# A change to a kernel

A Trainium2 kernel in Tile. Each change is traced through the code before it is run; then its result is given, and at the end why.

## The inputs

From the reference program:

~~~python
D_MODEL = 1024
BATCH = 1
SEQ = 256
DEPTH = 2
GRID_W = 64
CTX_LEN = 256
MIX = 256
N_BRANCH = 4
RET_HEADS = 4
RET_HEAD_DIM = MIX // RET_HEADS
CHUNK = 128
POOL_WINDOWS = (2, 4, 8, 16)
POOL_GROUP = MIX // len(POOL_WINDOWS)
FFT_GROUPS = 4
FFT_GROUP_DIM = MIX // FFT_GROUPS
D_FF = -(-8 * D_MODEL // (3 * 256)) * 256
IN_WIDTH = 9 * MIX + N_BRANCH * D_MODEL
ROPE_BASE = 10000.0
EPS = 1e-6
kernel_name = 'hybrid_retention_conv_fourier_pool_dit_block'
_drawn_inputs = setup_inputs
def setup_inputs(seed: int = 0) -> dict:
    key = jax.random.key(seed)
    ks = jax.random.split(key, 16)
    nrm = lambda k, shape, s: jax.random.normal(k, shape, jnp.float32) * s
    base_decay = jnp.asarray(np.log(2.0 ** (5 + np.arange(RET_HEADS)) - 1.0).astype(np.float32))
    return {
        'x': nrm(ks[0], (BATCH, SEQ, D_MODEL), 1.0),
        'c': nrm(ks[1], (BATCH, D_MODEL), 1.0),
        'ctx': nrm(ks[2], (BATCH, CTX_LEN, D_MODEL), 1.0),
        'c_ctx': nrm(ks[3], (D_MODEL,), 1.0),
        'w_mod': nrm(ks[4], (DEPTH, D_MODEL, 6 * D_MODEL), 0.5 * D_MODEL ** -0.5),
        'b_mod': nrm(ks[5], (DEPTH, 6 * D_MODEL), 0.02),
        'norm_g': 1.0 + nrm(ks[6], (DEPTH, 4, D_MODEL), 0.02),
        'w_in': nrm(ks[7], (DEPTH, D_MODEL, IN_WIDTH), D_MODEL ** -0.5),
        'ret_decay': base_decay[None, None, :] + nrm(ks[8], (DEPTH, 2, RET_HEADS), 0.1),
        'conv_w': nrm(ks[9], (DEPTH, 3, MIX), 3 ** -0.5),
        'pool_w': nrm(ks[10], (DEPTH, len(POOL_WINDOWS), POOL_GROUP, POOL_GROUP), POOL_GROUP ** -0.5),
        'pool_scale': 1.0 + nrm(ks[11], (DEPTH, MIX), 0.02),
        'w_branch': nrm(ks[12], (DEPTH, N_BRANCH, MIX, D_MODEL), MIX ** -0.5),
        'w_o': nrm(ks[13], (DEPTH, D_MODEL, D_MODEL), D_MODEL ** -0.5),
        'ffn_w_up': nrm(ks[14], (DEPTH, D_MODEL, 2 * D_FF), D_MODEL ** -0.5),
        'ffn_w_down': nrm(ks[15], (DEPTH, D_FF, D_MODEL), D_FF ** -0.5),
    }
def setup_inputs(seed=0):
    import zlib
    import numpy as np
    out = dict(_drawn_inputs(seed))
    spreads = {}
    factors = {}
    for name, (base, spread) in spreads.items():
        noise = np.random.default_rng([zlib.crc32(name.encode()), seed]).standard_normal(out[name].shape)
        drawn = base * np.exp(spread * noise) if base else spread * noise
        out[name] = __import__('jax').numpy.asarray(drawn.astype(out[name].dtype))
    for name, factor in factors.items():
        out[name] = (out[name] * factor).astype(out[name].dtype)
    return out
~~~

## The kernel

This version passes the check below. Parts that the changes do not touch are left out, as marked.

~~~python
from contextlib import ExitStack
from functools import partial
import concourse.bass as bass
import concourse.tile as tile
from concourse import mybir
from concourse._compat import with_exitstack
F32 = mybir.dt.float32
F32R = mybir.dt.float32r
BF16 = mybir.dt.bfloat16
AF = mybir.ActivationFunctionType
ALU = mybir.AluOpType
AX = mybir.AxisListType
PSUM = bass.MemoryType.PSUM
DRAM = bass.MemoryType.DRAM
P = 128
D = 1024
KC = D // P
SEQ = 256
MIX = 256
HEADS = 4
DH = 64
NBR = 4
DFF = 2816
NF = DFF // P
DEPTH = 2
EPS = 1e-6
LOG2E = 1.4426950408889634
VROW = 528
PIECE = 33
MOD_ORDER = (0, 2, 1, 3, 6, 8, 7, 9, 4, 5, 10, 11)
Q, K, V, G, BG, CG, XV, FU, PU, GATE = 0, 2, 4, 6, 8, 10, 12, 14, 16, 18
KEEP = 4
class Block:
    def __init__(self, src, name, n=1024, split=True, tag=None):
        self.src, self.name, self.n, self.split = src, name, n, split
        self.tag = tag or ("raw" if split else "mraw")
        self.raw = self.hi = self.lo = self.at = None
        self.done = False
class Step:
    def __init__(self, blocks, fn, free=None, tick=True, ahead=2):
        self.blocks, self.fn, self.tick, self.ahead = blocks, fn, tick, ahead
        self.free = blocks if free is None else free
class Weights:
    RAW, RING, SOON = 2, 4, 2
    def __init__(self, nc, raw, ring, steps, start):
        self.nc, self.rawp, self.ring = nc, raw, ring
        self.cutting, self.others = [], []
        for n, st in enumerate(steps):
            for b in st.blocks:
                if b.at is None:
                    b.at = n
                    (self.cutting if b.split else self.others).append(b)
        last = self.others[-1].at + 8
        for i, b in enumerate(self.cutting):
            b.nth = i
            if b.at > last and b.n == 1024 and i % 2:
                b.tag = "mraw"
        self.first = sorted((b for b in self.cutting + self.others if b.at < start), key=lambda b: b.at)
        for i, b in enumerate(self.first):
            b.tag = ("raw", "mraw")[i % 2]
        self.loaded = self.read = self.cut = 0
        self.prior = {"raw": [], "mraw": []}
        self.nth = -1
    def _load(self, b):
        prior = self.prior[b.tag]
        old = prior[-self.RAW] if len(prior) >= self.RAW else None
        if old is not None and not (old.hi is not None if old.split else old.done):
            return False
        n = 1280 if b.tag == "raw" else 1024
        b.raw = self.rawp.tile([P, n], F32, tag=b.tag, name=f"raw_{b.name}")[:, : b.n]
        prior.append(b)
        self.nc.sync.dma_start(b.raw, b.src)
        return True
    def _split(self, b):
        if b.nth >= self.RING and not self.cutting[b.nth - self.RING].done:
            return False
        b.hi = self.ring.tile([P, 1280], F32R, tag="hi", name=f"hi_{b.name}")[:, : b.n]
        b.lo = self.ring.tile([P, 1280], F32R, tag="lo", name=f"lo_{b.name}")[:, : b.n]
        self.nc.scalar.activation(b.hi, b.raw, AF.Copy)
        self.nc.vector.tensor_tensor(b.lo, b.raw, b.hi.bitcast(F32), op=ALU.subtract)
        return True
    def pump(self, step, blocks, ahead):
        if ahead < 0:
            return
# ... lines 85 to 87 left out
        more = True
        while more:
# ... lines 90 to 99 left out
            more = self.split_to(self.nth + ahead) or more
            if not self.first:
                more = self._others(step + self.SOON) or more
        assert all(b.raw is not None and (b.hi is not None or not b.split) for b in blocks)
    def split_to(self, nth):
        more = False
        while self.cut < self.loaded and self.cut <= nth and self._split(self.cutting[self.cut]):
            self.cut, more = self.cut + 1, True
        return more
    def _others(self, step):
        more = False
        while (
            self.read < len(self.others)
            and self.others[self.read].at <= step
            and self._load(self.others[self.read])
        ):
            self.read, more = self.read + 1, True
        return more
@with_exitstack
def kernel_body(ctx: ExitStack, tc: tile.TileContext, a: dict, out: bass.AP):
    ctx.enter_context(tc.manual_schedule())
    nc = tc.nc
    def pool(name, bufs=1, stack=ctx, **kw):
        return stack.enter_context(tc.tile_pool(name=name, bufs=bufs, reuse_waits="tile", **kw))
    cst = pool("cst")
    dram = pool("scr", space=DRAM)
    sm = pool("sm", 4)
    md = pool("md")
    hp = pool("hp")
    rawp = pool("rawp", Weights.RAW)
    ring = pool("ring", Weights.RING)
    ps_a = pool("ps_a", 4, space=PSUM)
    ps_b = pool("ps_b", 3, space=PSUM)
    ps_m = pool("ps_m", 1, space=PSUM)
    banks = {"a": ps_a, "b": ps_b, "m": ps_m}
    def bank(tag, name, shape=None):
        t = banks[tag].tile([P, 512], F32, tag=tag, name=name)
        return t if shape is None else cut(t, shape)
    def cut(t, shape):
        n = 1
        for x in shape:
            n *= x
        t = t[:, :n]
        if len(shape) == 2:
            t = t.rearrange("p (a b) -> p a b", b=shape[1])
        if len(shape) == 3:
            t = t.rearrange("p (a b c) -> p a b c", b=shape[1], c=shape[2])
        return t
    def load(pl, shape, src, name, eng=None, **kw):
        t = pl.tile(shape, F32, name=name, **kw)
        (eng or nc.sync).dma_start(t, src)
        return t
    def split(hi, lo, src):
        nc.scalar.activation(hi, src, AF.Copy)
        nc.vector.tensor_tensor(lo, src, hi.bitcast(F32), op=ALU.subtract)
    def mm3(ps, st, mv, first, last):
        nc.tensor.matmul(ps, lhsT=st[0], rhs=mv[0], start=first, stop=False)
        nc.tensor.matmul(ps, lhsT=st[0], rhs=mv[1], start=False, stop=False)
        nc.tensor.matmul(ps, lhsT=st[1], rhs=mv[0], start=False, stop=last)
    sides = []
    def tick(n=2):
        for g in sides[:n]:
            sides.remove(g)
            if next(g, "end") != "end":
                sides.append(g)
    cin = load(cst, [P, 2, KC], a["c_in"], "cin")
    decp = ExitStack()
    dec = pool("dec", stack=decp, side="right")
    ident = load(cst, [P, P], a["c_ident"], "ident", nc.scalar)
    rd = load(dec, [P, 18], a["ret"], "rd", nc.scalar)
    mhalf = cst.tile([P, 4], F32, name="mhalf")
    nc.vector.memset(mhalf, -0.5)
    two = dec.tile([P, 2 * PIECE], F32, name="two")
    nc.vector.memset(two, 2.0)
    cs = cst.tile([P, KC, 32], F32, name="cs")
    nc.vector.memset(cs, 0.0)
    csig = cst.tile([P, 2, KC], F32, name="csig")
# ... lines 177 to 185 left out
    gscr = dram.tile([DEPTH, P, 512], F32, name="gscr")
    def mod_mm(l, g, k, half, raw):
        if (l, g) not in mods:
            mods[l, g] = bank("m", f"modps{l}{g}")
        ps = mods[l, g]
        for j in range(2):
            q = 2 * half + j
            nc.tensor.matmul(
                ps[32 * q : 32 * q + 32, :],
                lhsT=cs[:, k, :],
                rhs=raw[:, j * 512 : (j + 1) * 512],
                start=(k == 0),
                stop=(k == KC - 1),
            )
    def mod_tiles(l, g):
        return [cst.tile([P, 2, KC], F32, name=f"{n}{l}{g}") for n in ("am", "sh")]
    def mod_cols(l, g, half, tiles, rows):
        pt = bank("b", f"modt{l}{g}{half}", [4, 64])
        hs = slice(64 * half, 64 * half + 64)
# ... lines 205 to 215 left out
    def mod_end(l, g, const):
        if g < 2:
            rows = md.tile([P, 512], F32, tag="rows", name="modrows")
# ... lines 219 to 224 left out
        else:
            rows = md.tile([P, 512], F32, tag="rows", name="grows")
# ... lines 227 to 229 left out
            yield
    def mod_steps(l, g):
        res = []
        for k in range(KC):
            bl = [Block(a["w_mod"][l, g, k, h], f"mod{l}{g}{k}{h}", split=False) for h in range(2)]
            def fn(k=k, bl=bl):
                for h in range(2):
                    mod_mm(l, g, k, h, bl[h].raw)
                if k == KC - 1 and g < 2:
                    end = mod_end(l, g, None)
                    next(end)
                    sides.append(end)
            res.append(Step(bl, fn, tick=False))
        if g == 2:
            const = Block(a["mod_row"][l], f"modrow{l}", split=False)
            res.append(Step([const], lambda: list(mod_end(l, g, const)), tick=False))
        return res
    def gate_row(pl, l, which, s):
        t = pl.tile([P, 2, 512], F32, tag="grow", name=f"grow{l}{which}{s}", bufs=2)
        row = gscr[l, 64 * which + s : 64 * which + s + 1, :]
        nc.sync.dma_start(t, bass.AP(row.tensor, row.offset, [[0, P], [32 * 512, 2], [1, 512]]))
        return t.rearrange("p a b -> p (a b)")
    vscr = [dram.tile([DEPTH * HEADS, VROW], F32, name=f"vscr{i}") for i in range(2)]
    kdec = cst.tile([P, DEPTH, 2, 2, HEADS], F32, name="kdec")
    def decays():
        n = 18
        t = lambda name: dec.tile([P, n], F32, name=name)
        neg, mag, e, den, s, s2, pol, lg = (t(x) for x in ("dneg", "dmag", "de", "dden", "ds", "ds2", "dpol", "dlg"))
        nc.vector.tensor_scalar(neg, rd, -1.0, None, op0=ALU.mult)
        nc.vector.tensor_tensor(mag, neg, rd, op=ALU.min)
        nc.vector.tensor_scalar(mag, mag, LOG2E, None, op0=ALU.mult)
        nc.gpsimd.tensor_tensor(e, two[:, :n], mag, op=ALU.pow)
        yield
        nc.vector.tensor_scalar(den, e, 2.0, None, op0=ALU.add)
        nc.vector.reciprocal(den, den)
        nc.vector.tensor_tensor(s, e, den, op=ALU.mult)
        nc.vector.tensor_tensor(s2, s, s, op=ALU.mult)
        nc.vector.tensor_scalar(pol, s2, 1.0 / 19.0, None, op0=ALU.mult)
        for c in (17, 15, 13, 11, 9, 7, 5, 3):
            nc.vector.scalar_tensor_tensor(pol, pol, 1.0 / c, s2, op0=ALU.add, op1=ALU.mult)
            if c in (15, 5):
                yield
        nc.vector.scalar_tensor_tensor(pol, pol, 1.0, s, op0=ALU.add, op1=ALU.mult)
        nc.vector.tensor_scalar(neg, rd, 0.0, None, op0=ALU.min)
        nc.vector.scalar_tensor_tensor(lg, pol, -2.0, neg, op0=ALU.mult, op1=ALU.add)
        nc.vector.tensor_scalar(lg, lg, LOG2E, None, op0=ALU.mult)
        yield
        y = dec.tile([P, 2 * PIECE], F32, name="dy")
        nc.vector.tensor_scalar(y, e12[:, 0, :], lg[:, 0:1], None, op0=ALU.mult)
        nc.vector.scalar_tensor_tensor(y, e12[:, 1, :], lg[:, 1:2], y, op0=ALU.mult, op1=ALU.add)
        ky = dec.tile([P, DEPTH, 2, 2, HEADS], F32, name="dky")
        for l in range(DEPTH):
            for jt in range(2):
                for d in range(2):
                    c0 = 2 + (l * 2 + d) * HEADS
                    nc.vector.tensor_scalar(
                        ky[:, l, jt, d, :], lg[:, c0 : c0 + HEADS], kexp[:, jt, d : d + 1], None, op0=ALU.mult
                    )
        v = dec.tile([P, 2 * PIECE], F32, name="dv")
        kf = ky.rearrange("p a b c d -> p (a b c d)")
        nc.gpsimd.tensor_tensor(kdec.rearrange("p a b c d -> p (a b c d)"), two[:, :32], kf, op=ALU.pow)
        yield
        nc.gpsimd.tensor_tensor(v, two, y, op=ALU.pow)
        yield
        for i in range(2):
            nc.sync.dma_start(
                vscr[i].rearrange("a (b c) -> (a b) c", c=PIECE), v[:, i * PIECE : (i + 1) * PIECE]
            )
    def square(src, acc):
        junk = sm.tile([P, 512], BF16, tag="junk", name="junk", bufs=1)
        nc.scalar.activation(junk, src, AF.Square, scale=1.0 / 32.0, accum_out=acc)
    def rstd2(ss):
        ms = sm.tile([P, 1], F32, tag="ms", name="ms")
        nc.vector.tensor_scalar(ms, ss[:, 0:1], ss[:, 1:2], EPS, op0=ALU.add, op1=ALU.add)
        r = sm.tile([P, 1], F32, tag="rs", name="rs")
        nc.gpsimd.tensor_tensor(r, ms, mhalf[:, 0:1], op=ALU.pow)
        return r
    def pair(name):
        return sm.tile([P, 2], F32, tag="ss", name=name, bufs=6)
    halves = [slice(0, 512), slice(512, 1024)]
    cuts = []
    def cut_lows():
        while cuts:
            lo, f, hi = cuts.pop(0)
            nc.vector.tensor_tensor(lo, f, hi.bitcast(F32), op=ALU.subtract)
    def modulate(todo, s, am, sh, h, end):
        sl = slice(s * SEQ, (s + 1) * SEQ)
        fs = []
        for n, (k, src) in enumerate(todo):
            f = sm.tile([P, SEQ], F32, tag="hf", name="hf", bufs=4)
            sc, b = am[:, s, k : k + 1], sh[:, s, k : k + 1]
            if n % 2:
                nc.scalar.activation(f, src, AF.Identity, scale=sc, bias=b)
            else:
                nc.vector.tensor_scalar(f, src, sc, b, op0=ALU.mult, op1=ALU.add)
            fs.append(f)
        cut_lows()
        for (k, _), f in zip(todo, fs):
            nc.scalar.activation(h[0][k][:, sl], f, AF.Copy)
            cuts.append((h[1][k][:, sl], f, h[0][k][:, sl]))
        if end:
            cut_lows()
    def new_h(T, name):
        return [
            [hp.tile([P, T], F32R, tag=f"h{x}{k}", name=f"{name}{x}{k}") for k in range(KC)]
            for x in ("hi", "lo")
        ]
    xs = {}
    right = {}
    class Chain:
        def __init__(self, l, which, s, acc, ptag, hnext):
            self.l, self.which, self.s, self.acc, self.ptag, self.hnext = l, which, s, acc, ptag, hnext
            self.ts = (2 * s, 2 * s + 1)
            self.last = l == DEPTH - 1 and which == 1
            self.prod, self.rs, self.grow = {}, {}, None
        def load(self):
            self.grow = gate_row(right["g"], self.l, self.which, self.s)
        def one(self, t):
            acc = self.acc[t]
            self.prod[t] = right["g"].tile([P, 1024], F32, tag="big", name=f"prod{t}")
            ss = pair("ss")
            for n in range(2):
                square(acc[n], ss[:, n : n + 1])
                nc.vector.tensor_tensor(self.prod[t][:, halves[n]], acc[n], self.grow[:, halves[n]], op=ALU.mult)
            self.rs[t] = rstd2(ss)
# ... lines 355 to 367 left out
        def three(self, t):
            if not self.last:
                nc.vector.tensor_scalar(self.prod[t], xs[t], self.rs[t][:, 0:1], None, op0=ALU.mult)
        def turn(self, k0):
            l, which, s = self.l, self.which, self.s
            am, sh = mods[l, 1] if which == 0 else mods[l + 1, 0]
            todo = []
            for k in (k0, k0 + 1):
                pt = bank(self.ptag, f"xt{l}{which}{s}{k}")[:, :SEQ]
                for i, t in enumerate(self.ts):
                    nc.tensor.transpose(
                        pt[:, i * P : (i + 1) * P], self.prod[t][:, k * P : (k + 1) * P], ident
                    )
                todo.append((k, pt))
            modulate(todo, s, am, sh, self.hnext(), k0 == KC - 2)
        def norms(self, ts):
            return [partial(f, t) for f in (self.one, self.two, self.three) for t in ts]
        def turns(self):
            return [partial(self.turn, k0) for k0 in range(0, KC, 2)]
    def staged(fns, wait=0):
        for _ in range(wait):
            yield
        for f in fns:
            f()
            yield
    ACC = {0: "aa", 1: "aa", 2: "bb", 3: "bm"}
    def doer(steps):
        def do(*fns):
            steps.append(Step([], lambda: [f() for f in fns], tick=False))
        return do
    def tail(steps, bl, fn, nt, chains, eager, before=None):
        do = doer(steps)
# ... lines 400 to 420 left out
    def mixer(l, h, hnext, start=None):
        T = 512 if l == 0 else 256
        NS = T // SEQ
        NT = T // P
        ptag = ["b"]
        outer, early, late = ExitStack(), ExitStack(), ExitStack()
        P_ = {}
        steps = []
        def rt(tag, shape, name, bufs=1):
            n = 1
            for x in shape:
                n *= x
            return cut(P_["t"].tile([P, n], F32, tag=tag, name=name, bufs=bufs), shape)
        def ot(shape, name):
            return cut(P_["o"].tile([P, T + 32], F32, tag="o", name=name), shape)
        br, fix = [], {}
        vt = []
        do, at = doer(steps), partial
        def begin():
            bp = pool(f"br{l}", stack=outer)
            P_["m"] = pool(f"mg{l}", 2 if l == 0 else 4, stack=outer)
            P_["t"] = pool(f"rt{l}", stack=early)
            P_["o"] = pool(f"op{l}", 5 if l == 0 else 4, stack=early)
            for i in range(NBR):
                br.append([[bp.tile([P, T], F32R, name=f"br{l}{i}{c}{x}") for c in range(2)] for x in range(2)])
            t = P_["t"]
            vt.extend(rt(f"v{s}", [2, HEADS, DH], f"v{l}{s}") for s in range(2))
            fix["kt"] = rt("kt", [2, MIX], f"kt{l}")
            fix["pw"] = t.tile([P, 2, P], F32, name=f"pw{l}")
            nc.vector.memset(fix["pw"], 0.0)
        def fixed():
            t = P_["t"]
            fix["rope"] = load(t, [P, 2, SEQ], a["c_rope"], f"rope{l}")
            fix["fcs"] = load(t, [P, 2 * P], a["c_fd"], f"fcs{l}")
            fix["fcn"] = load(t, [P, 2, 2, SEQ], a["c_fn"], f"fcn{l}")
            for c in range(2):
                for j in range(2):
                    b = slice(j * DH, (j + 1) * DH)
                    nc.sync.dma_start(fix["pw"][b, c, b], a["pool_w"][l, 2 * c + j])
        def proj(blk, name, ps=None, cols=slice(0, T)):
            if ps is None:
                ps = bank(ptag[0], name)[:, :T]
# ... lines 463 to 472 left out
        def center(ps, t):
            v3 = ps.rearrange("p (h d) -> p h d", d=DH)
            vm = sm.tile([P, HEADS], F32, tag="vm", name=f"vm{l}{t}")
            nc.vector.tensor_reduce(vm, v3, axis=AX.X, op=ALU.add)
            nc.vector.scalar_tensor_tensor(
                vt[t // 2][:, t % 2],
                vm.unsqueeze(2).to_broadcast([P, HEADS, DH]),
                -1.0 / DH,
                v3,
                op0=ALU.mult,
                op1=ALU.add,
            )
# ... lines 485 to 499 left out
        qk = {}
        def rotated(blk, isq, c):
            if NS == 1 and not isq:
                name = f"kps{l}{c}"
                rotate(proj(blk, name, bank(ptag[0], name), slice(0, 2 * SEQ)), isq, c)
            else:
                rotate(proj(blk, f"qps{l}{c}"), isq, c)
        def rotate(ps, isq, c):
            n = "q" if isq else "k"
            both = NS == 2 or not isq
            dst = rt(n, [2 * SEQ if both else SEQ], f"{n}{l}{c}", 2)
            raw = rt("rr", [2, SEQ], "roper")
            scale = 0.125 if isq else 1.0
            nc.scalar.activation(raw[:, 0, :], ps[:, :SEQ], AF.Copy, scale=scale)
            if both:
                nc.scalar.activation(dst[:, SEQ:], ps[:, SEQ:], AF.Copy, scale=scale)
            nc.vector.stream_shuffle(raw[:, 1, :], raw[:, 0, :], [(i + 16) % 32 for i in range(32)])
            nc.vector.tensor_tensor(raw, raw, fix["rope"], op=ALU.mult)
            nc.vector.tensor_tensor(dst[:, :SEQ], raw[:, 0, :], raw[:, 1, :], op=ALU.add)
            qk[n, c] = dst
        def g_step(blk, c):
            ps = proj(blk, f"gps{l}{c}")
            gs = rt("g", [T], f"g{l}{c}", 2)
            nc.scalar.activation(gs, ps, AF.Sigmoid)
            nc.vector.tensor_tensor(gs, gs, ps, op=ALU.mult)
            qk["g", c] = gs
            if c == 0:
                sides.append(both())
        def both():
            yield from retention(0)
            yield
            yield from retention(1)
        def vrow(i, hh, at, dims):
            row = vscr[i][l * HEADS + hh : l * HEADS + hh + 1, 0:1]
            return bass.AP(row.tensor, row.offset + at, dims)
        def retention(c):
# ... lines 536 to 599 left out
            def variance(s, ys):
                pv = bank("a", f"var{l}{c}{s}", [2, 2])
                for t in range(2):
                    nc.tensor.matmul(
                        pv[:, t, :], lhsT=ys[:, 0, t * P : (t + 1) * P], rhs=bsel, start=True, stop=True
                    )
                ms = sm.tile([P, 4], F32, tag="vms", name="vms")
                nc.vector.tensor_scalar(ms, pv.rearrange("p a b -> p (a b)"), EPS, None, op0=ALU.add)
                nc.gpsimd.tensor_tensor(ms, ms, mhalf, op=ALU.pow)
                rx = rt("rx", [4, DH], "rx", 2)
                nc.vector.tensor_copy(rx, ms.unsqueeze(2).to_broadcast([P, 4, DH]))
                return rx.rearrange("p a d -> p (a d)")
            def normed(s, ys, rx):
                pr = bank("a", f"yr{l}{c}{s}")[:, :SEQ]
                for t in range(2):
                    ts = slice(t * P, (t + 1) * P)
                    nc.tensor.matmul(pr[:, ts], lhsT=rx[:, ts], rhs=ident, start=True, stop=True)
                gy = ys[:, 1, :]
                nc.vector.tensor_tensor(gy, gy, pr, op=ALU.mult)
                sl = slice(s * SEQ, (s + 1) * SEQ)
                split(br[0][0][c][:, sl], br[0][1][c][:, sl], gy)
# ... lines 621 to 660 left out
        PW = SEQ + 16
# ... lines 662 to 686 left out
            def rest():
                yield
                pm = bank("a", f"pm{l}{c}")[:, :T]
                nc.tensor.matmul(
                    pm, lhsT=fix["pw"][:, c, :], rhs=z.rearrange("p s n -> p (s n)"), start=True, stop=True
                )
                f = ot([T], "pmf")
                nc.scalar.activation(f, pm, AF.Copy, scale=chan[:, l, c, 3:4])
                split(br[3][0][c], br[3][1][c], f)
# ... lines 696 to 698 left out
        def conv_cg(blk, c):
            ps = proj(blk, f"cg{l}{c}")
            cv["c"] = ot([T], "cgs")
            nc.scalar.activation(cv["c"], ps, AF.Copy)
# ... lines 703 to 715 left out
        def conv_bg(blk, c):
            ps = proj(blk, f"bg{l}{c}")
            w = cv["w"]
            nc.vector.tensor_tensor(w, w, ps, op=ALU.mult)
            split(br[1][0][c], br[1][1][c], w)
        def w_in(cb):
            return Block(a["w_in"][l, cb], f"in{l}{cb}")
        def add(fn, cb, *args):
            b = w_in(cb)
            steps.append(Step([b], lambda: fn(b, *args)))
        def add_many(fn, bl):
            steps.append(Step(bl, lambda: fn(bl)))
        def set_tag(t):
            ptag[0] = t
        def v_blocks():
            return [Block(a["w_v"][l, i], f"v{l}{i}") for i in range(2)]
        def qkg_steps(c):
            add(rotated, K + c, False, c)
            add(rotated, Q + c, True, c)
            add(g_step, G + c, c)
        def conv_steps(c):
            add(conv_cg, CG + c, c)
            add(conv_xv, XV + c, c)
            add(conv_bg, BG + c, c)
        mg, merged = {}, {}
        acc = {}
        def gate(blk, m, i):
            ps = proj(blk, f"gate{l}{m}{i}")
            sg = P_["m"].tile([P, T], F32, tag="sg", name="sg", bufs=2)
# ... lines 745 to 749 left out
            if m not in mg:
                mg[m] = P_["m"].tile([P, T], F32, tag="mg", name="mg")
# ... lines 752 to 755 left out
        def close_early():
            drain_sides()
            early.close()
            P_["l"] = pool(f"lt{l}", stack=late)
            if l == 0:
                decp.close()
                xp = pool("xp", side="right")
                right["g"] = pool("gp", 2, side="right")
                for t in range(4):
                    src = a["x"] if t < 2 else a["ctx"]
                    xs[t] = load(xp, [P, D], src[(t % 2) * P : (t % 2 + 1) * P, :], f"xr{t}")
        def merge(m):
            parts = [P_["l"].tile([P, T], F32R, name=f"m{x}{l}{m}") for x in ("h", "l")]
            split(*parts, mg.pop(m))
            merged[m] = parts
        lead = 2 if l == 0 else 3
        GATES = [(m, i) for i in (1, 2, 3, 0) for m in range(lead)]
        GATES += [(m, i) for m in range(lead, KC) for i in (1, 2, 3, 0)]
        NFILL = 2
        seen = {}
        def gate_steps(todo):
            for m, i in todo:
                b = Block(a["w_gate"][l, m, i], f"gt{l}{m}{i}", 1280)
                steps.append(Step([b], lambda b=b, m=m, i=i: gate(b, m, i)))
                seen[m] = seen.get(m, 0) + 1
                if seen[m] == NBR:
                    if m == 0:
                        do(close_early)
                    do(at(merge, m))
        steps.append(Step([], begin, tick=False, ahead=-1 if l == 0 else 2))
        if l == 0:
            vps, kps = {}, {}
            def clear():
                z = rt("rr", [SEQ], "zero").bitcast(BF16)
                nc.vector.memset(z, 0.0)
                for i in range(2):
                    vps[i], kps[i] = bank("a", f"vps{i}", [2, MIX]), bank("a", f"kps{i}")
                    for ps in (vps[i].rearrange("p a b -> p (a b)"), kps[i]):
                        nc.tensor.matmul(ps, lhsT=z[:, :P], rhs=z, start=True, stop=False)
            def v_part(w, half, t):
                ps, ts = vps[t // 2][:, t % 2, :], slice(t * P, (t + 1) * P)
                for i in range(4):
                    k, sl = 4 * half + i, slice(i * MIX, (i + 1) * MIX)
                    mm3(ps, (h[0][k][:, ts], h[1][k][:, ts]), (w.hi[:, sl], w.lo[:, sl]), False, k == KC - 1 and t % 2 == 1)
                if half and t % 2:
                    for j in range(2):
                        center(vps[t // 2][:, j, :], t - 1 + j)
            def k_part(w, half, c, s):
                cols = slice(s * SEQ, (s + 1) * SEQ)
                for i in range(4):
                    k, sl = 4 * half + i, slice(i * MIX + c * P, i * MIX + (c + 1) * P)
                    mm3(kps[c][:, cols], (w.hi[:, sl], w.lo[:, sl]), (h[0][k][:, cols], h[1][k][:, cols]), False, k == KC - 1 and s == 1)
            steps += start(rt, ot, v_part, k_part, fixed, clear)
            for c in range(2):
                do(lambda c=c: rotate(kps[c], False, c))
            for c in range(2):
                add(rotated, Q + c, True, c)
                add(g_step, G + c, c)
            for c in range(2):
                add(fourier, FU + c, c)
                conv_steps(c)
            for c in range(2):
                add(pooling, PU + c, c)
        else:
            do(lambda: set_tag("a"))
            do(fixed)
            conv_steps(0)
            conv_steps(1)
            add(fourier, FU, 0)
            add(fourier, FU + 1, 1)
            gate_steps(GATES[:NFILL])
            do(drain_sides, lambda: set_tag("b"))
            add_many(lambda b: [v_step(b, s) for s in range(2)], v_blocks())
            qkg_steps(0)
            qkg_steps(1)
            for c in range(2):
                add(pooling, PU + c, c)
        def wo(blk, m, ts):
            for t in ts:
                if t not in acc:
                    acc[t] = [bank(ACC[t][n], f"wo{l}{t}{n}") for n in range(2)]
                st = [x[:, t * P : (t + 1) * P] for x in merged[m]]
                for n in range(2):
                    mm3(acc[t][n], st, (blk.hi[:, halves[n]], blk.lo[:, halves[n]]), m == 0, m == KC - 1)
        chains = [Chain(l, 0, s, acc, "ab"[s] if NS == 2 else "b", hnext) for s in range(NS)]
        gate_steps(GATES[NFILL if l else 0 :])
        do(*[c.load for c in chains])
        bl = [Block(a["w_o"][l, m], f"wo{l}{m}") for m in range(KC)]
        tail(steps, bl, lambda b, m, ts: wo(b, m, ts), NT, chains, [(2, 3)] if l == 0 else [(0,), (1,)])
        def close():
            late.close()
            outer.close()
        return steps, close, chains
    def ffn(l, h, hnext, before, chains):
        T = 512 if l == 0 else 256
        NS = T // SEQ
        outer, early, late = ExitStack(), ExitStack(), ExitStack()
        P_ = {}
        sh_, sl_, sc_ = [], [], []
        steps = []
        do, at = doer(steps), partial
        def begin():
            P_["s"] = pool(f"s{l}", stack=outer)
            P_["t"] = pool(f"ft{l}", 2, stack=early)
        pps = {}
        def up_mm(blk, b, cols, tag):
            if b not in pps:
                pps[b] = bank(tag, f"up{l}{b}")[:, :T]
            for k in range(KC):
                sl = slice(k * P, (k + 1) * P)
                mm3(
                    pps[b][:, cols],
                    (blk.hi[:, sl], blk.lo[:, sl]),
                    (h[0][k][:, cols], h[1][k][:, cols]),
                    k == 0,
                    k == KC - 1,
                )
        sgs = {}
        def up_a(f):
            sg = P_["t"].tile([P, T], F32, tag="sg", name="fsg")
            nc.scalar.activation(sg, pps[f], AF.Sigmoid)
            nc.vector.tensor_tensor(sg, sg, pps[f], op=ALU.mult)
            sgs[f] = sg
        def up_u(f):
            sg, u = sgs.pop(f), pps[NF + f]
            sf = P_["t"].tile([P, SEQ], F32, tag="sf", name="sf")
            nc.vector.tensor_tensor(sf, sg[:, :SEQ], u[:, :SEQ], op=ALU.mult)
            if NS == 2:
                sc = P_["s"].tile([P, SEQ], F32, name=f"sc{f}")
                nc.vector.tensor_tensor(sc, sg[:, SEQ:], u[:, SEQ:], op=ALU.mult)
                sc_.append(sc)
            hi = P_["s"].tile([P, SEQ], F32R, name=f"shi{f}")
            lo = P_["s"].tile([P, SEQ], F32R, name=f"slo{f}")
# ... lines 889 to 891 left out
        def up_block(b):
            return Block(a["w_up"][l, b], f"up{l}{b}")
# ... lines 894 to 905 left out
                def fn(f=f, b=b, blk=blk):
                    up_mm(blk, b, ctx_, None)
                    (up_a if b == f else up_u)(f)
# ... lines 909 to 916 left out
                def fn(f=f, b=b, blk=blk):
                    up_mm(blk, b, slice(0, T), "b")
                    (up_a if b == f else up_u)(f)
                steps.append(Step([blk], fn))
        acc, csplit = {}, {}
        def ctx_split(k):
            hi = P_["c"].tile([P, SEQ], F32R, tag="chi", name="chi")
            lo = P_["c"].tile([P, SEQ], F32R, tag="clo", name="clo")
            split(hi, lo, sc_[k])
            csplit[k] = (hi, lo)
        def down(blk, k, ts):
            for t in ts:
                if t not in acc:
                    acc[t] = [bank(ACC[t][n], f"dn{l}{t}{n}") for n in range(2)]
                if t == 2 and k not in csplit:
                    ctx_split(k)
                part = (sh_[k], sl_[k]) if t < 2 else csplit[k]
                st = [x[:, (t % 2) * P : (t % 2 + 1) * P] for x in part]
                for n in range(2):
                    mm3(acc[t][n], st, (blk.hi[:, halves[n]], blk.lo[:, halves[n]]), k == 0, k == NF - 1)
        def mid():
            early.close()
            P_["c"] = pool(f"fc{l}", KEEP, stack=late)
        ends = [Chain(l, 1, s, acc, "ab"[s], hnext) for s in range(NS)]
        do(*[c.load for c in ends])
        if NS == 2:
            do(mid)
        bl = [Block(a["w_down"][l, k], f"dn{l}{k}") for k in range(NF)]
        tail(steps, bl, down, T // P, ends, [] if l == 0 else [(0,), (1,)], ctx_split if NS == 2 else None)
        def close():
            late.close()
            early.close()
            outer.close()
        return steps, close
    def drain_sides():
        while sides:
            tick()
    def weave(steps, extra, first, last):
        res, extra, n, put = [], list(extra), 0, 0
        total = len(extra)
        for st in steps:
            res.append(st)
            if st.blocks and st.tick:
                n += 1
                while extra and put < total * (n - first) / (last - first):
                    res.append(extra.pop(0))
                    put += 1
        assert not extra
        return res
    h = {}
    def get_h(key, T):
        def fn():
            if key not in h:
                h[key] = new_h(T, f"h{key}")
            return h[key]
        return fn
    h0 = get_h(0, 512)()
    def begin(rt, ot, v_part, k_part, fixed, clear):
        xn, xt, steps = {}, [], []
        tiles = mod_tiles(0, 0)
        decay = decays()
        def x_load(t, new):
            src = a["x"] if t < 2 else a["ctx"]
            xn[t] = [new(f"x{t}{n}") for n in range(2)]
            for n in range(2):
                nc.sync.dma_start(xn[t][n], src[(t % 2) * P : (t % 2 + 1) * P, halves[n]])
        def x_norm(ts):
            r = {}
            for t in ts:
                ss = pair("ss0")
                for n in range(2):
                    square(xn[t][n], ss[:, n : n + 1])
                r[t] = rstd2(ss)
            for t in ts:
                for n in range(2):
                    nc.vector.tensor_scalar(xn[t][n], xn[t][n], r[t][:, 0:1], None, op0=ALU.mult)
        def x_turn(s, k0):
            pt = bank("b", f"x0t{s}{k0}", [2, SEQ])
            for j in range(2):
                k = k0 + j
                for i, t in enumerate((2 * s, 2 * s + 1)):
                    src = xn[t][k // 4][:, (k % 4) * P : (k % 4 + 1) * P]
                    nc.tensor.transpose(pt[:, j, i * P : (i + 1) * P], src, ident)
            return pt
        def lat_turn():
            i = len(xt)
            x = rt("qg"[i % 2], [2, SEQ], f"x0s{i}", 2)
            nc.vector.tensor_copy(x, x_turn(0, 2 * i))
            xt.append(x)
        def hidden(s, half):
            for i in (2 * half, 2 * half + 1):
                x = x_turn(1, 2 * i) if s else xt[i]
                modulate([(2 * i + j, x[:, j, :]) for j in range(2)], s, *tiles, h0, i % 2 == 1)
        def mod_first(half, k, blk):
            mod_mm(0, 0, k, half, blk.raw)
            if k == KC - 1:
                hs = slice(64 * half, 64 * half + 64)
                rows = md.tile([P, 512], F32, tag="rows", name="modrows")
                nc.scalar.activation(rows[hs], mods[0, 0][hs], AF.Copy)
                mod_cols(0, 0, half, tiles, rows)
        def add(*fns, blocks=(), free=None):
            steps.append(Step(list(blocks), lambda: [f() for f in fns], free=free, tick=False, ahead=0))
        def mod_step(half, k, *fns):
            b = Block(a["w_mod"][0, 0, k, half], f"mod00{k}{half}", split=False)
            add(partial(mod_first, half, k, b), *fns, blocks=[b])
        def part(fn, half, b, free, *args):
            add(partial(fn, b, half, *args), blocks=[b], free=[b] if free else [])
        vb = [Block(a["w_v"][0, i], f"v0{i}") for i in range(2)]
        kb = [Block(a["w_k0"][i], f"k0{i}") for i in range(2)]
        V_ = lambda half, t: part(v_part, half, vb[half], t == 3, t)
        K_ = lambda half, c, s: part(k_part, half, kb[half], c * s == 1, c, s)
        def more():
            next(decay)
        def ctx_load():
            x_load(2, lambda n: rt("am", [512], n, 3))
            x_load(3, lambda n: rt("ys", [512], n, 2))
        def late():
            weights.split_to(2)
            hidden(0, 1)
            weights.split_to(3)
        add(lambda: [x_load(t, partial(ot, [512])) for t in range(2)])
        steps[-1].ahead = -1
        add(clear, more)
        steps[-1].ahead = -1
        mod_step(0, 0, lambda: x_norm((0, 1)))
        mod_step(0, 1)
        mod_step(0, 2)
        mod_step(0, 3, lat_turn, more)
        mod_step(0, 4, lat_turn, more)
        mod_step(0, 5, lat_turn, more)
        mod_step(0, 6, lat_turn, more, ctx_load)
        mod_step(0, 7, lambda: weights.split_to(0), lambda: hidden(0, 0))
        V_(0, 0)
        V_(0, 1)
        K_(0, 0, 0)
        mod_step(1, 0, lambda: x_norm((2, 3)), more)
        K_(0, 1, 0)
        mod_step(1, 1)
        mod_step(1, 2, lambda: hidden(1, 0))
        V_(0, 2)
        mod_step(1, 3)
        mod_step(1, 4)
        V_(0, 3)
        mod_step(1, 5)
        mod_step(1, 6)
        K_(0, 0, 1)
        mod_step(1, 7, late)
        K_(0, 1, 1)
        for t in range(2):
            V_(1, t)
        add(lambda: hidden(1, 1), fixed)
        for c in range(2):
            K_(1, c, 0)
        for t in (2, 3):
            V_(1, t)
        for c in range(2):
            K_(1, c, 1)
        add(lambda: list(decay))
        return steps
    mix0, end0, ch0 = mixer(0, h0, get_h("m0", 512), begin)
    start = [st.tick for st in mix0].index(True)
    steps = weave(mix0, mod_steps(0, 1) + mod_steps(0, 2) + mod_steps(1, 0), 6, 46)
    class Later:
        def __init__(self, key):
            self.key = key
        def __getitem__(self, i):
            return h[self.key][i]
    ff0, end1 = ffn(0, Later("m0"), get_h("f0", 512), end0, ch0)
    steps += weave(ff0, mod_steps(1, 1) + mod_steps(1, 2), 5, 42)
    mix1, end2, ch1 = mixer(1, Later("f0"), get_h("m1", 256))
    mix1.insert(0, Step([], end1, tick=False))
    steps += mix1
    ff1, end3 = ffn(1, Later("m1"), None, end2, ch1)
    steps += ff1
    weights = Weights(nc, rawp, ring, steps, start)
    for n, st in enumerate(steps):
        weights.pump(n, st.blocks, st.ahead)
        st.fn()
        for b in st.free:
            b.done = True
        if st.tick:
            tick()
    drain_sides()
    end3()
def _layouts(v):
    import numpy as np
    c = np.ascontiguousarray
    d = {"x": c(v["x"][0]), "ctx": c(v["ctx"][0])}
    d["c_in"] = c(np.stack([v["c"][0].reshape(KC, P).T, v["c_ctx"].reshape(KC, P).T], 1))
    wm = v["w_mod"].reshape(DEPTH, KC, P, 12, 512)[:, :, :, list(MOD_ORDER)]
    wm = wm.reshape(DEPTH, KC, P, 3, 2, 2, 512).transpose(0, 3, 1, 4, 2, 5, 6)
    d["w_mod"] = c(wm).reshape(DEPTH, 3, KC, 2, P, 1024)
    b = v["b_mod"].reshape(DEPTH, 6, KC, P)[:, [0, 1, 3, 4]]
    d["b_col"] = c(b.transpose(3, 0, 1, 2))
    d["g_col"] = c(v["norm_g"][:, [0, 2]].reshape(DEPTH, 2, KC, P).transpose(3, 0, 1, 2))
    rows = [v["b_mod"].reshape(DEPTH, 12, 512)[:, [4, 5, 10, 11]], v["norm_g"][:, [1, 3]].reshape(DEPTH, 4, 512)]
    d["mod_row"] = np.repeat(np.concatenate(rows, 2), 32, axis=1)
    wi = v["w_in"].reshape(DEPTH, KC, P, 50, P).transpose(0, 3, 2, 1, 4)
    d["w_in"] = c(wi).reshape(DEPTH, 50, P, 1024)
    wv = v["w_in"][:, :, 512:768].reshape(DEPTH, 2, 4, P, MIX).transpose(0, 1, 3, 2, 4)
    d["w_v"] = c(wv).reshape(DEPTH, 2, P, 1024)
    wk = v["w_in"][0][:, 256:512].reshape(2, 4, P, MIX).transpose(0, 2, 1, 3)
    d["w_k0"] = c(wk).reshape(2, P, 1024)
    wg = d["w_in"][:, GATE:].reshape(DEPTH, NBR, KC, P, 1024).transpose(0, 2, 1, 3, 4)
    wb = v["w_branch"].reshape(DEPTH, NBR, 2, P, KC, P).transpose(0, 4, 1, 3, 2, 5)
    d["w_gate"] = np.concatenate([wg, wb.reshape(DEPTH, KC, NBR, P, 2 * P)], 4)
    d["w_in"] = c(d["w_in"][:, :GATE])
    d["w_o"] = c(v["w_o"]).reshape(DEPTH, KC, P, D)
    wu = v["ffn_w_up"].reshape(DEPTH, KC, P, 2 * NF, P).transpose(0, 3, 2, 1, 4)
    d["w_up"] = c(wu).reshape(DEPTH, 2 * NF, P, 1024)
    d["w_down"] = c(v["ffn_w_down"]).reshape(DEPTH, NF, P, D)
    chan = np.concatenate([v["conv_w"], v["pool_scale"][:, None]], 1)
    d["chan"] = c(chan.reshape(DEPTH, 4, 2, P).transpose(3, 0, 2, 1))
    d["pool_w"] = c(v["pool_w"])
    r = v["ret_decay"]
    byrow = np.repeat(r.transpose(0, 2, 1).reshape(DEPTH * HEADS, 2), 16, axis=0)
    d["ret"] = c(np.concatenate([byrow, np.repeat(r.reshape(1, 16), P, axis=0)], 1))
    return d
def _constants():
# ... lines 1136 to 1168 left out
def kernel(**inputs):
# ... lines 1170 to 1175 left out
    for name, x in feed.items():
        arrays[f"in_{name}"] = x
        args[name] = nc.dram_tensor(f"in_{name}", x.shape, mybir.dt.from_np(x.dtype), kind="ExternalInput").ap()
    out = nc.dram_tensor("out_0", (SEQ, D), F32, kind="ExternalOutput").ap()
# ... lines 1180 to 1184 left out
~~~

## The check

Each version is built for the chip and then run in the instruction-level simulator with its race detector on. The run must end, and the outputs must be finite and agree with the reference within bounds. A version can fail by a data race, a semaphore race, a deadlock, NaN or inf, wrong values, a read of memory that it has not written, or a refusal by the build. The simulator fills memory that was never written with NaN and refuses most reads of bytes that still belong to an earlier tile. Tile gives a tile its slot at its first write; tiles of one tag take their slots in the order in which the code first writes them, while other ready work may be reordered; a deadlock over slots is found when the kernel is built.

## Change 1, to the kernel above

~~~diff
--- before.py
+++ after.py
@@ -30,6 +30,7 @@
 MOD_ORDER = (0, 2, 1, 3, 6, 8, 7, 9, 4, 5, 10, 11)
 Q, K, V, G, BG, CG, XV, FU, PU, GATE = 0, 2, 4, 6, 8, 10, 12, 14, 16, 18
 KEEP = 4
+WARM = (3,)
 class Block:
     def __init__(self, src, name, n=1024, split=True, tag=None):
         self.src, self.name, self.n, self.split = src, name, n, split
@@ -128,13 +129,16 @@
     hp = pool("hp")
     rawp = pool("rawp", Weights.RAW)
     ring = pool("ring", Weights.RING)
-    ps_a = pool("ps_a", 4, space=PSUM)
-    ps_b = pool("ps_b", 3, space=PSUM)
-    ps_m = pool("ps_m", 1, space=PSUM)
-    banks = {"a": ps_a, "b": ps_b, "m": ps_m}
-    def bank(tag, name, shape=None):
-        t = banks[tag].tile([P, 512], F32, tag=tag, name=name)
+    psum = pool("psum", space=PSUM)
+    banks = {"a": [0, 1, 2, 3], "b": [4, 5, 6], "m": [7]}
+    def bank(tag, name, shape=None, keep=False):
+        i = banks[tag].pop(0)
+        if not keep:
+            banks[tag].append(i)
+        t = psum.tile([P, 512], F32, tag=f"bank{i}", name=name)
         return t if shape is None else cut(t, shape)
+    def keep_not():
+        banks["b"] = [4, 5, 6]
     def cut(t, shape):
         n = 1
         for x in shape:
@@ -784,14 +788,23 @@
                     do(at(merge, m))
         steps.append(Step([], begin, tick=False, ahead=-1 if l == 0 else 2))
         if l == 0:
-            vps, kps = {}, {}
+            vps, kps, qps = {}, {}, {}
             def clear():
                 z = rt("rr", [SEQ], "zero").bitcast(BF16)
                 nc.vector.memset(z, 0.0)
+                yield
                 for i in range(2):
                     vps[i], kps[i] = bank("a", f"vps{i}", [2, MIX]), bank("a", f"kps{i}")
-                    for ps in (vps[i].rearrange("p a b -> p (a b)"), kps[i]):
-                        nc.tensor.matmul(ps, lhsT=z[:, :P], rhs=z, start=True, stop=False)
+                for n in (0, *WARM):
+                    for i in range(2):
+                        for ps in (vps[i].rearrange("p a b -> p (a b)"), kps[i]):
+                            for _ in range(n or 1):
+                                nc.tensor.matmul(ps, lhsT=z[:, :P], rhs=z, start=n == 0, stop=False)
+                    yield
+                for i in range(2):
+                    qps[i] = bank("b", f"qps{i}", keep=True)
+                    nc.tensor.matmul(qps[i], lhsT=z[:, :P], rhs=z, start=True, stop=False)
+                yield
             def v_part(w, half, t):
                 ps, ts = vps[t // 2][:, t % 2, :], slice(t * P, (t + 1) * P)
                 for i in range(4):
@@ -800,16 +813,17 @@
                 if half and t % 2:
                     for j in range(2):
                         center(vps[t // 2][:, j, :], t - 1 + j)
-            def k_part(w, half, c, s):
-                cols = slice(s * SEQ, (s + 1) * SEQ)
+            def qk_part(w, half, isq, c, s):
+                cols, ps = slice(s * SEQ, (s + 1) * SEQ), (qps if isq else kps)[c]
                 for i in range(4):
                     k, sl = 4 * half + i, slice(i * MIX + c * P, i * MIX + (c + 1) * P)
-                    mm3(kps[c][:, cols], (w.hi[:, sl], w.lo[:, sl]), (h[0][k][:, cols], h[1][k][:, cols]), False, k == KC - 1 and s == 1)
-            steps += start(rt, ot, v_part, k_part, fixed, clear)
+                    hi, lo = h[0][k][:, cols], h[1][k][:, cols]
+                    mm3(ps[:, cols], (w.hi[:, sl], w.lo[:, sl]), (hi, lo), False, k == KC - 1 and s == 1)
+                if half and s == 1:
+                    rotate(ps, isq, c)
+            steps += start(rt, ot, v_part, qk_part, fixed, clear())
+            do(keep_not)
             for c in range(2):
-                do(lambda c=c: rotate(kps[c], False, c))
-            for c in range(2):
-                add(rotated, Q + c, True, c)
                 add(g_step, G + c, c)
             for c in range(2):
                 add(fourier, FU + c, c)
@@ -971,7 +985,7 @@
             return h[key]
         return fn
     h0 = get_h(0, 512)()
-    def begin(rt, ot, v_part, k_part, fixed, clear):
+    def begin(rt, ot, v_part, qk_part, fixed, clear):
         xn, xt, steps = {}, [], []
         tiles = mod_tiles(0, 0)
         decay = decays()
@@ -1003,10 +1017,13 @@
             x = rt("qg"[i % 2], [2, SEQ], f"x0s{i}", 2)
             nc.vector.tensor_copy(x, x_turn(0, 2 * i))
             xt.append(x)
+        def hidden_part(s, half, i):
+            i += 2 * half
+            x = x_turn(1, 2 * i) if s else xt[i]
+            modulate([(2 * i + j, x[:, j, :]) for j in range(2)], s, *tiles, h0, i % 2 == 1)
         def hidden(s, half):
-            for i in (2 * half, 2 * half + 1):
-                x = x_turn(1, 2 * i) if s else xt[i]
-                modulate([(2 * i + j, x[:, j, :]) for j in range(2)], s, *tiles, h0, i % 2 == 1)
+            for i in range(2):
+                hidden_part(s, half, i)
         def mod_first(half, k, blk):
             mod_mm(0, 0, k, half, blk.raw)
             if k == KC - 1:
@@ -1023,59 +1040,70 @@
             add(partial(fn, b, half, *args), blocks=[b], free=[b] if free else [])
         vb = [Block(a["w_v"][0, i], f"v0{i}") for i in range(2)]
         kb = [Block(a["w_k0"][i], f"k0{i}") for i in range(2)]
+        qb = [Block(a["w_q0"][i], f"q0{i}") for i in range(2)]
         V_ = lambda half, t: part(v_part, half, vb[half], t == 3, t)
-        K_ = lambda half, c, s: part(k_part, half, kb[half], c * s == 1, c, s)
+        K_ = lambda half, c, s: part(qk_part, half, kb[half], c * s == 1, False, c, s)
+        Q_ = lambda half, c, s: part(qk_part, half, qb[half], c * s == 1, True, c, s)
         def more():
             next(decay)
         def ctx_load():
             x_load(2, lambda n: rt("am", [512], n, 3))
             x_load(3, lambda n: rt("ys", [512], n, 2))
         def late():
-            weights.split_to(2)
+            weights.split_to(3)
             hidden(0, 1)
-            weights.split_to(3)
-        add(lambda: [x_load(t, partial(ot, [512])) for t in range(2)])
-        steps[-1].ahead = -1
-        add(clear, more)
+            weights.split_to(5)
+        opening = lambda: next(clear)
+        x_turns = lambda half, i: lambda: hidden_part(1, half, i)
+        add(lambda: [x_load(t, partial(ot, [512])) for t in range(2)], opening, more)
         steps[-1].ahead = -1
         mod_step(0, 0, lambda: x_norm((0, 1)))
         mod_step(0, 1)
-        mod_step(0, 2)
-        mod_step(0, 3, lat_turn, more)
+        mod_step(0, 2, lat_turn, lat_turn)
+        mod_step(0, 3, lat_turn)
         mod_step(0, 4, lat_turn, more)
-        mod_step(0, 5, lat_turn, more)
-        mod_step(0, 6, lat_turn, more, ctx_load)
-        mod_step(0, 7, lambda: weights.split_to(0), lambda: hidden(0, 0))
-        V_(0, 0)
-        V_(0, 1)
+        mod_step(0, 5, more, ctx_load)
+        mod_step(0, 6, more, opening)
+        mod_step(0, 7, lambda: weights.split_to(0), opening, lambda: hidden(0, 0))
+        for t in range(2):
+            V_(0, t)
         K_(0, 0, 0)
-        mod_step(1, 0, lambda: x_norm((2, 3)), more)
         K_(0, 1, 0)
+        mod_step(1, 0, lambda: x_norm((2, 3)), opening, more)
+        Q_(0, 0, 0)
         mod_step(1, 1)
-        mod_step(1, 2, lambda: hidden(1, 0))
+        Q_(0, 1, 0)
+        mod_step(1, 2, x_turns(0, 0))
+        mod_step(1, 3, x_turns(0, 1))
         V_(0, 2)
-        mod_step(1, 3)
+        V_(0, 3)
         mod_step(1, 4)
-        V_(0, 3)
+        K_(0, 0, 1)
         mod_step(1, 5)
+        K_(0, 1, 1)
         mod_step(1, 6)
-        K_(0, 0, 1)
         mod_step(1, 7, late)
-        K_(0, 1, 1)
-        for t in range(2):
-            V_(1, t)
-        add(lambda: hidden(1, 1), fixed)
+        for c in range(2):
+            Q_(0, c, 1)
+        V_(1, 0)
+        add(x_turns(1, 0))
+        V_(1, 1)
+        add(x_turns(1, 1), fixed)
         for c in range(2):
             K_(1, c, 0)
+        for c in range(2):
+            Q_(1, c, 0)
         for t in (2, 3):
             V_(1, t)
         for c in range(2):
             K_(1, c, 1)
+        for c in range(2):
+            Q_(1, c, 1)
         add(lambda: list(decay))
         return steps
     mix0, end0, ch0 = mixer(0, h0, get_h("m0", 512), begin)
     start = [st.tick for st in mix0].index(True)
-    steps = weave(mix0, mod_steps(0, 1) + mod_steps(0, 2) + mod_steps(1, 0), 6, 46)
+    steps = weave(mix0, mod_steps(0, 1) + mod_steps(0, 2) + mod_steps(1, 0), 2, 42)
     class Later:
         def __init__(self, key):
             self.key = key
@@ -1117,6 +1145,8 @@
     d["w_v"] = c(wv).reshape(DEPTH, 2, P, 1024)
     wk = v["w_in"][0][:, 256:512].reshape(2, 4, P, MIX).transpose(0, 2, 1, 3)
     d["w_k0"] = c(wk).reshape(2, P, 1024)
+    wq = v["w_in"][0][:, :256].reshape(2, 4, P, MIX).transpose(0, 2, 1, 3)
+    d["w_q0"] = c(wq).reshape(2, P, 1024)
     wg = d["w_in"][:, GATE:].reshape(DEPTH, NBR, KC, P, 1024).transpose(0, 2, 1, 3, 4)
     wb = v["w_branch"].reshape(DEPTH, NBR, 2, P, KC, P).transpose(0, 4, 1, 3, 2, 5)
     d["w_gate"] = np.concatenate([wg, wb.reshape(DEPTH, KC, NBR, P, 2 * P)], 4)
~~~

### Trace

1. The hunks in order.
 - `WARM = (3,)` is a constant.
 - Three PSUM pools (4+3+1) become one pool with tags `bank0`..`bank7`, one slot each. `bank()` rotates Python lists; `keep=True` takes an index out, and `keep_not` restores `[4, 5, 6]`.
 - `clear` becomes a generator with four yields. It adds zero matmuls and two kept banks, `qps`.
 - `k_part` becomes `qk_part`, which also rotates; the Q steps of `add(rotated, Q + c, ...)` disappear.
 - `hidden` is cut into `hidden_part`.
 - The opening schedule is reordered, with `qb` blocks, changed `split_to` bounds and fewer `more` calls.
 - `weave` moves from 6, 46 to 2, 42.
 - `w_q0` joins the layouts.

2. PSUM space. Eight tags of `[P, 512]` F32 are eight banks of 2 KiB, which fills the 16 KiB per partition exactly. Each list index names its own tag, so no two live tiles share a bank.

3. Generator trips. `next(clear)` is called in the first step (memset of `z`), in `mod_step(0, 6)` (four `start=True` matmuls), in `mod_step(0, 7)` (warm) and in `mod_step(1, 0)` (`qps`). Four calls meet four yields, so no StopIteration arises. `vps` and `kps` exist before `V_(0, 0)`, and `qps` before `Q_(0, 0, 0)`, which follows `mod_step(1, 0)`.

4. Do the warm matmuls disturb sums? For n=0, `range(n or 1)` runs once with `start=True`. For n=3 it runs three times with `start=False`, before any `v_part`, adding 0·0. The Trainium skill's PSUM page says a matmul without the first flag adds where the bit is set. The n=0 matmul covered all 128 partitions and 512 columns, so the bits are set and the sums stay 0. later `mm3` calls of `v_part` and `qk_part` pass `first=False`, so no second clear hits their halves that share a bank. `z` is 256 F32 seen as 512 BF16, all memset. Its `rr` slot is next needed by `rotate`, after the last `z` read.

5. Bank `b` rotation by hand. Four `lat_turn` take 4, 5, 6, 4, leaving `[5, 6, 4]`. The printed allocation of `mod_cols` half 0 takes 5, leaving `[6, 4, 5]`. `qps[0]` takes 6 and `qps[1]` takes 4, leaving `[5]`. Can one bank serve the rest? Each `x_turn(1, ...)` writes bank 5 and `modulate` reads it into `f` in the same call; the pending `cuts` hold only `f` and `h`. The `mod_cols` of half 1 then takes 5 again. The rest of `mod_cols` is left out; one allocation is shown. `keep_not` comes after both `rotate` calls on `qps`, so bank 4 next waits only for earlier reads.

6. Does fixed rotation deadlock elsewhere? Tag `a` cycles through four, `b` through three, `m` through one. `Chain.turn` holds two at a time. `wo` and `down` take aa/aa/bb/bm: at most four a, three b, one m, the whole of each list. A bank held in `retention`, `fourier` or `tail` across four other `a` allocations would matter; those lines are left out, so nothing is concluded. The printed `variance` and `normed` each read their bank at once.

7. Weight loads. `first` in order of `at`: M00..M07 (0–7), V0 8, K0 9, M10 10, Q0 11, M11..M17 (12–18), V1 19, K1 20, Q1 21. Tags alternate with two slots each, so block i needs block i−4 freed. Block 11 needs M07 done, which precedes `Q_(0, 0, 0)`. Block 12 needs V0 split, done in `mod_step(0, 7)`. Block 13 needs K0 split, at `K_(0, 0, 0)`. Block 15 (M14) needs Q0 split, at `Q_(0, 0, 0)`. Blocks 19, 20, 21 need M14, M15, M16 done, all before `mod_step(1, 7)`. The loading loop is partly left out, but no wait points forward.

8. The ring of four with six blocks. In `late`, `split_to(3)` cuts V1 (nth 3 < 4). `split_to(5)` cuts K1, needing V0 done (`V_(0, 3)`, `t == 3`, after `mod_step(1, 3)`), and Q1, needing K0 done (`K_(0, 1, 1)`, after `mod_step(1, 5)`). Both hold. G0 (nth 6) needs Q0 done, set by `Q_(0, 1, 1)`; G1 (nth 7) needs V1 done, set by `V_(1, 3)`.

9. Are hidden states complete before reads? `hidden_part(1, 0, 0)` leaves its low parts in `cuts`; `hidden_part(1, 0, 1)` has i=1, so `end` flushes, before `V_(0, 2)`. `late` runs i=2 and 3 and flushes. `x_turns(1, 0)` leaves context columns uncut while `V_(1, 1)` reads only columns 128–255; `x_turns(1, 1)` flushes before `V_(1, 2)`, `K_(1, c, 1)` and `Q_(1, c, 1)`. At most four `hf` tiles live, matching `bufs=4`. Half 1 of the modulation is made by `mod_first` before `late` in the same step.

10. `rotate` inputs. `fixed` loads `rope` in the `x_turns(1, 1)` step, before `K_(1, 0, 1)`. Tag `q` held `x0s0` and `x0s2`, both last read by `late`, before the first q tile. The stop flag falls at half 1, s=1, and that same call rotates, after both column halves are summed. `qk["q", c]` exists before the first `g_step` starts `retention`.

11. `w_q0` takes columns 0–255, where `Q = 0` places two blocks, in the `w_k0` layout; `i * MIX + c * P` matches. `kernel` is partly left out, but its `for name, x in feed.items()` declares inputs by name.

12. `decays` has six yields; five `more` calls remain and `list(decay)` finishes it before any `g_step`. In `weave`, ticked steps before `tail` number 2+2+6+2+32 = 44, above 42, so `extra` empties and its assert holds.

13. Weighing. No fault is found on printed lines. The riskiest access is the reuse of `b` banks around the kept `qps`; `banks[tag].append(i)` being skipped under `keep`, plus `do(keep_not)` after the rotations, closes it. What remains open is a long-held `a` bank in unseen lines. The forecast is a pass.

Verdict before the run: it passes the check (chance of passing: 86 in 100).

### Result

The version passed the check.

## Why change 1 passed

A near version deadlocked:

~~~text
DeadlockException: Deadlock detected!
Tile wo031_3225 (needed by I-3229, InstMatmult from kernel.py::160) is waiting for a slot of tag 'bank7' of pool 'psum' (bufs=1); all of that tag's slots are held by modps10_2705.
Tile raw_wo06_3266 (needed by I-3267, InstDMACopy from kernel.py::73) is waiting for a slot of tag 'raw' of pool 'rawp' (bufs=2); all of that tag's slots are held by raw_wo04_3198, raw_wo05_3236.
Tile hi_wo04_3262 (needed by I-3264, InstActivation from kernel.py::80) is waiting for a slot of tag 'hi' of pool 'ring' (bufs=4); all of that tag's slots are held by hi_wo00_3094, hi_wo01_3144, hi_wo02_3194, hi_wo03_3232.
[cut]
~~~

From that version to this one:

~~~diff
--- before.py
+++ after.py
@@ -31,5 +31,5 @@
 Q, K, V, G, BG, CG, XV, FU, PU, GATE = 0, 2, 4, 6, 8, 10, 12, 14, 16, 18
 KEEP = 4
-WARM = 3
+WARM = (3,)
 class Block:
     def __init__(self, src, name, n=1024, split=True, tag=None):
@@ -796,9 +796,9 @@
                 for i in range(2):
                     vps[i], kps[i] = bank("a", f"vps{i}", [2, MIX]), bank("a", f"kps{i}")
-                for n in (1, WARM):
+                for n in (0, *WARM):
                     for i in range(2):
                         for ps in (vps[i].rearrange("p a b -> p (a b)"), kps[i]):
-                            for _ in range(n):
-                                nc.tensor.matmul(ps, lhsT=z[:, :P], rhs=z, start=True, stop=False)
+                            for _ in range(n or 1):
+                                nc.tensor.matmul(ps, lhsT=z[:, :P], rhs=z, start=n == 0, stop=False)
                     yield
                 for i in range(2):
@@ -1104,5 +1104,5 @@
     mix0, end0, ch0 = mixer(0, h0, get_h("m0", 512), begin)
     start = [st.tick for st in mix0].index(True)
-    steps = weave(mix0, mod_steps(0, 1) + mod_steps(0, 2) + mod_steps(1, 0), 6, 46)
+    steps = weave(mix0, mod_steps(0, 1) + mod_steps(0, 2) + mod_steps(1, 0), 2, 42)
     class Later:
         def __init__(self, key):
~~~

The deciding place is `bank7`. `banks["m"]` is `[7]`, so every `modps` tile and, through `ACC[3]` = "bm", tile `wo031` share one slot. All eight `mod_mm` steps of group (1, 0) must therefore come before the first write of `wo031`.

`weave` places them. `total` is 8 + 9 + 8 = 25. Moving Q into the opening cuts the ticked steps before `tail` from 46 to 44.

With `2, 42`, n = 40 gives 25·38/40 = 23.75, so 24 are put. At n = 41, 24.375 puts the 25th, three ticked steps before the last gate.

With `6, 46`, the near version put 24 by n = 44 and the 25th, the k = 7 step holding the `stop` matmul and `mod_end`, only at n = 45, past the gates. The message shows this: `wo031_3225` waits for 'bank7', held by `modps10_2705`. The full `raw` and `hi` slots are likely consequences.

The same `6, 46` was safe in the earlier kernel because its 46 ticked steps put n = 45 before `tail`.

The rule, that a tile waits for the one slot of its tag until the holder is released, comes from the message. The `WARM` edits are not named by it.

On a chip. No chip run of this version is shown, and a pass in the simulator leaves that open.

The trace in hindsight. The forecast was right. Step 12 decided it: 44 ticked steps against 42, so `extra` empties before `tail`. It tested only the assert and never linked that count to `bank7`. Step 6 counted "one m" for `wo` without asking whether `modps10` still held it.

Step 13 is false in "The riskiest access is the reuse of `b` banks": the near run broke on `bank7`, tag `m`. Step 10 is false in "both last read by `late`": `x0s0` is last read by `hidden(0, 0)` in `mod_step(0, 7)`; only `x0s2` is read by `late`.

Steps 5, 6 and 7 left doubts on unseen lines (`mod_cols`, the long-held `a` bank, the loading loop); the pass settles them for the simulator.

To carry over. When a change removes ticked steps from a list into which other steps are woven by count, recompute where the last woven step lands, and check that it still precedes the first write of any later tile sharing its single PSUM slot.
